# A change to a kernel

A Trainium2 kernel in raw Bass. Each change is traced through the code before it is run; then its result is given, and at the end why.

## The inputs

From the reference program:

~~~python
D_MODEL = 1024
BATCH = 1
SEQ = 1024
DEPTH = 2
N_A = DEPTH // 2
N_B = DEPTH - N_A
RET_HEADS = 4
RET_QK_DIM = D_MODEL // RET_HEADS
RET_V_DIM = 2 * D_MODEL // RET_HEADS
RET_CHUNK = 128
ROPE_BASE = 10000.0
RET_IN_WIDTH = 2 * RET_HEADS * RET_QK_DIM + 2 * RET_HEADS * RET_V_DIM
FOX_HEADS = 16
FOX_HEAD_DIM = D_MODEL // FOX_HEADS
Q_BLOCK = 128
FORGET_BIAS_CENTER = 2.0
D_FF = 4 * D_MODEL
EPS = 1e-6
MAX_POS_OFFSET = 4096
kernel_name = "yoco_retention_forgetting_attention_adaln"
_drawn_inputs = setup_inputs
def setup_inputs(seed: int = 0) -> dict:
    key = jax.random.key(seed)
    ks = jax.random.split(key, 24)
    f32 = jnp.float32
    D = D_MODEL
    def w(k, shape, fan_in, s=1.0):
        return jax.random.normal(k, shape, f32) * (s * fan_in ** -0.5)
    def gain(k, shape):
        return 1.0 + 0.02 * jax.random.normal(k, shape, f32)
    x = jax.random.normal(ks[0], (BATCH, SEQ, D), f32)
    c = jax.random.normal(ks[1], (BATCH, D), f32)
    offset = jax.random.randint(ks[2], (BATCH, 1), 0, MAX_POS_OFFSET, dtype=jnp.int32)
    positions = offset + jnp.arange(SEQ, dtype=jnp.int32)[None, :]
    return {
        "x": x,
        "c": c,
        "positions": positions,
        "norm_mix_gain": gain(ks[3], (DEPTH, D)),
        "norm_mlp_gain": gain(ks[4], (DEPTH, D)),
        "w_ada": w(ks[5], (DEPTH, D, 6 * D), D, 0.5),
        "b_ada": 0.02 * jax.random.normal(ks[6], (DEPTH, 6 * D), f32),
        "w_mlp_in": w(ks[7], (DEPTH, D, D_FF), D),
        "w_mlp_out": w(ks[8], (DEPTH, D_FF, D), D_FF),
        "ret_w_in": w(ks[9], (N_A, D, RET_IN_WIDTH), D),
        "ret_norm_gain": gain(ks[10], (N_A, RET_HEADS, RET_V_DIM)),
        "ret_w_out": w(ks[11], (N_A, RET_HEADS * RET_V_DIM, D), RET_HEADS * RET_V_DIM),
        "kv_norm_gain": gain(ks[12], (D,)),
        "kv_w_ada": w(ks[13], (D, 2 * D), D, 0.5),
        "kv_b_ada": 0.02 * jax.random.normal(ks[14], (2 * D,), f32),
        "kv_w": w(ks[15], (D, 2 * D + FOX_HEADS), D),
        "forget_bias": FORGET_BIAS_CENTER + 0.1 * jax.random.normal(ks[16], (FOX_HEADS,), f32),
        "k_norm_gain": gain(ks[17], (FOX_HEAD_DIM,)),
        "fox_w_in": w(ks[18], (N_B, D, 2 * D), D),
        "q_norm_gain": gain(ks[19], (N_B, FOX_HEAD_DIM)),
        "fox_w_out": w(ks[20], (N_B, D, D), D),
    }
def setup_inputs(seed=0):
    import zlib
    import numpy as np
    out = dict(_drawn_inputs(seed))
    spreads = {}
    factors = {'norm_mix_gain': 7.494,
     'norm_mlp_gain': 4.746,
     'ret_norm_gain': 8.0,
     'kv_norm_gain': 31.413,
     'kv_b_ada': 8.0,
     'forget_bias': 8.0,
     'k_norm_gain': 32.922,
     'q_norm_gain': 32.906}
    for name, (base, spread) in spreads.items():
        noise = np.random.default_rng([zlib.crc32(name.encode()), seed]).standard_normal(out[name].shape)
        drawn = base * np.exp(spread * noise) if base else spread * noise
        out[name] = __import__('jax').numpy.asarray(drawn.astype(out[name].dtype))
    for name, factor in factors.items():
        out[name] = (out[name] * factor).astype(out[name].dtype)
    return out
~~~

## The kernel

This version passes the check below. Parts that the changes do not touch are left out, as marked.

~~~python
from contextlib import ExitStack
import numpy as np
import concourse.bass as bass
from concourse import mybir
ALU = mybir.AluOpType
ACT = mybir.ActivationFunctionType
AX = mybir.AxisListType
F32 = mybir.dt.float32
F32R = mybir.dt.float32r
BF16 = mybir.dt.bfloat16
I32 = mybir.dt.int32
P = 128
D = 1024
S = 1024
KT = D // P
HALF = 512
RET_HEADS = 4
RET_DK = D // RET_HEADS
RET_DV = 2 * D // RET_HEADS
VT = RET_DV // P
FOX_HEADS = 16
# ... lines 22 to 29 left out
W_FOX = 80
W_MLP1 = 84
A_QK, A_V, A_G, A_MLP0 = 8, 24, 40, 56
A_FK, A_FV, A_FF, A_FQ, A_OG, A_MLP1, A_OUT = 88, 96, 104, 105, 113, 121, 153
D_RET, D_MLP0, D_FOX, D_MLP1, D_END = 0, 32, 96, 112, 176
Z_RET, Z_MLP0, Z_FOX, Z_MLP1 = 0, 32, 64, 80
# ... lines 36 to 38 left out
ADA0, ADA1, ADAKV = 0, 48, 96
class Tally:
    def __init__(self, sem):
        self.sem, self.n, self.run = sem, 0, 0
# ... lines 43 to 55 left out
def build(nc, x, vec_a, vec_b, forget_bias, positions, w_ada, kv_w_ada, w_mlp_in, w_mlp_out, ret_w_in,
          ret_w_out, kv_w, fox_w_in, fox_w_out, ret_decay, out):
    with ExitStack() as ctx:
        def sem(name):
            return ctx.enter_context(nc.semaphore(name))
        def sb(name, shape, dt=F32):
            return ctx.enter_context(nc.sbuf_tensor(name, shape, dt))
        def region(nbytes, *layouts):
# ... lines 64 to 66 left out
                    sets.append([scope.enter_context(nc.sbuf_tensor(n, s, d)) for n, s, d in layout])
                    assert nc.sbuf_base - base <= nbytes + 64, (layout[0][0], nc.sbuf_base - base)
# ... lines 69 to 82 stand in the diff
            32 * 1024,
            [("z_hi", [P, 4, S], F32R), ("z_lo", [P, 4, S], F32R)],
            [("stage", [P, 6, S], F32), ("cosT", [P, S], F32), ("sinT", [P, S], F32)],
# ... lines 86 to 89 left out
        misc = sb("misc", [P, 5, S])
        low_tiles = sb("low_tiles", [P, 2, S])
        ident = sb("ident", [P, P])
# ... lines 93 to 95 left out
        ident_b = sb("ident_b", [P, P], BF16)
        mask_b = sb("mask_b", [P, P], BF16)
        ada = sb("ada", [P, 112])
        bias_a = sb("bias_a", [P, 112])
        vec = sb("vec", [P, 67])
# ... lines 101 to 109 stand in the diff
        rows_a, rows_b = low_tiles[0:112, 1, 0:P], low_tiles[0:67, 1, P:2 * P]
        wf_raw = low_tiles[:, 1, 2 * P:3 * P].rearrange("p (k n) -> p k n", n=FOX_HEADS)
        relu_out = misc[:, 2:4, :]
        sq_out = misc[:, 0:2, :]
        ada_raw = misc[:, 0:2, :]
        ada_acc = misc[:, 2, :]
        y_ret = misc[:, 0:2, :].rearrange("p a (b n) -> p (a b) n", n=HALF)
        y_sq = misc[:, 2, :].rearrange("p (b n) -> p b n", n=HALF)
# ... lines 118 to 126 stand in the diff
        bank = [ps[:, b // 2, b % 2, :] for b in range(8)]
        ada_ps = bank[6]
        stat_ps = pair[0]
        def scratch(name, shape):
            return nc.dram_tensor(name, shape, F32, kind="Internal").ap()
# ... lines 132 to 142 stand in the diff
        w_loaded = [sem(f"w_loaded{i}") for i in range(2)]
# ... lines 144 to 147 left out
        a_full, a_free = sem("a_full"), sem("a_free")
        d_full, d_free = sem("d_full"), sem("d_free")
# ... lines 150 to 161 left out
        hn_done = sem("hn_done")
        z_ready, z_hi_done, z_lo_done = sem("z_ready"), sem("z_hi_done"), sem("z_lo_done")
# ... lines 164 to 167 left out
        ysq_added, yvar_full, yvar_ready, yrstd_done = (
# ... lines 169 to 196 stand in the diff
            return t[:, slot, k * 256 + u * P:k * 256 + (u + 1) * P]
        def out_part(t, slot, m, k):
# ... lines 199 to 206 left out
        def _(sp):
            sp.dma_start(rows_a, vec_a).then_inc(small_loaded, 16)
# ... lines 209 to 258 left out
            sp.dma_start(wf_raw, in_w(kv_w)[:, :, 2 * D:2 * D + FOX_HEADS]).then_inc(wf_loaded, 16)
            for base, w in ((W_FK, kv_w), (W_FQ, fox_w_in)):
# ... lines 261 to 269 stand in the diff
                sp.dma_start(out[t * P:(t + 1) * P, :], out_stage[:, t, :]).then_inc(out_done, 16)
            sp.wait_ge(out_done, 16 * 8)
        @block.gpsimd
        def _(pool):
            nc.gpsimd.memset(ident[:], 0.0).then_inc(const_step, 1)
            nc.gpsimd.memset(ident_b[:], 0.0).then_inc(const_step, 1)
            nc.gpsimd.memset(mask_b[:], 0.0).then_inc(const_step, 1)
# ... lines 277 to 286 left out
            def wait_run(waited, value):
                pool.wait_ge(const_ready, 3)
                pool.wait_ge(waited, value)
            def spill(slot, dst, waited, value):
                wait_run(waited, value)
                pool.dma_start(dst, stage[:, slot, :]).then_inc(stage_dma[slot], 16)
            def v_tiles(dst, unit):
                return dst.rearrange("(b p) n -> p b n", p=P)[:, :, bass.ds(unit * P, P)]
# ... lines 295 to 321 left out
            def load_head(h):
                def tokens(src, first, hf):
                    return src[bass.ds(first, 2), :, hf * HALF:(hf + 1) * HALF].rearrange("a p n -> p a n")
                for hf in range(2):
# ... lines 326 to 331 left out
                    pool.dma_start(rv[:, 4 * hf:4 * hf + 4, :], rows).then_inc(ret_loaded[hf], 16)
# ... lines 333 to 339 left out
            with pool.Fori(1, RET_HEADS) as h:
                wait_run(att_done, h)
                load_head(h)
                wait_run(y_used, h * 8)
# ... lines 344 to 364 stand in the diff
                for j in range(4):
                    spill(j, og_s[bass.ds(i * 4 + j, 1)].rearrange("a p n -> p (a n)"),
# ... lines 367 to 400 stand in the diff
            def prep(p, slot, first=False):
                act.wait_ge(w_loaded[slot], (p // 2) * 16 + 16 if isinstance(p, int) else p * 8 + (16 - 8 * slot))
                if not first:
                    act.wait_ge(w_begun, p)
                nc.scalar.activation(w_hi[:, slot, :], w_raw[:, slot, :], ACT.Copy).then_inc(hi_done, 1)
# ... lines 406 to 513 left out
            def head_norm_phase(trips, w_base, a_base, slot_base, u_base):
                def evac_head(i, j):
                    evac(i * 4 + a_base, j, (a_base + j) % 2, i * 16 + slot_base)
                def head_squares(i, j):
                    act.wait_ge(a_free, i * 4 + (a_base + j + 1))
                    act.wait_ge(hn_done, i * 4 + (u_base + j + 1))
                    nc.scalar.activation(stage[:, T_SLOT + j % 2, :], stage[:, j, :], ACT.Square)\
                      .then_inc(hsq_ready, 1)
                def head_root(i, j):
                    t = stage[:, T_SLOT + j % 2, :]
                    act.wait_ge(hsum_full, i * 4 + (u_base + j + 1))
# ... lines 525 to 530 stand in the diff
                        evac_head(i, j)
                        head_squares(i, j)
                    prep(i * 2 + (w_base + 2), 0)
                    evac_head(i, 2)
# ... lines 535 to 544 stand in the diff
            head_norm_phase(2, W_FK, A_FK, E_FK, 0)
            act.wait_ge(wf_zero, 2)
            act.wait_ge(wf_loaded, 16)
            nc.scalar.activation(wf_hi[:, :, 0:FOX_HEADS], wf_raw, ACT.Copy).then_inc(wf_hi_done, 1)
            in_phase(2, W_FV, A_FV, E_FV, 0)
            act.wait_ge(a_full, A_FF + 1)
            nc.scalar.activation(misc[0:FOX_HEADS, 0, :], pair[A_FF % 2][0:FOX_HEADS, :], ACT.Identity,
                                 bias=f_bias[:, 0:1]).then_inc(a_free, 1)
            h_high(3, ADA1, old_h_used=A_FQ)
            act.wait_ge(f_abs, 1)
            nc.scalar.activation(misc[0:FOX_HEADS, 1, :], misc[0:FOX_HEADS, 1, :], ACT.Exp, scale=-1.0)\
              .then_inc(f_exp, 1)
# ... lines 557 to 599 stand in the diff
            mlp(7, W_MLP1, A_MLP1, ZR_MLP1, last=True)
            for t in range(8):
                act.wait_ge(a_full, A_OUT + t + 1)
                nc.scalar.activation(out_stage[:, t, :], pair[(A_OUT + t) % 2], ACT.Copy).then_inc(a_free, 1)
        @block.vector
        def _(dve):
            step = Tally(dve_step)
            TT, TS, STT = nc.vector.tensor_tensor, nc.vector.tensor_scalar, nc.vector.scalar_tensor_tensor
# ... lines 608 to 610 left out
            def prep(p, slot):
                dve.wait_ge(hi_done, p + 1)
                TT(w_lo[:, slot, :], w_raw[:, slot, :], w_hi[:, slot, :].bitcast(F32), ALU.subtract)\
                    .then_inc(lo_done, 1)
# ... lines 615 to 636 left out
            def normed(b, after_two=None):
                def low(k):
                    dve.wait_ge(h_hi_done, 8 * b + k + 1)
                    TT(h_lo[:, k, :], stage[:, 2 + k % 2, :], h_hi[:, k, :].bitcast(F32), ALU.subtract)\
                        .then_inc(h_lo_done, 1)
                for k in range(KT):
                    TT(stage[:, k % 2, :], xT[:, k, :], rstd, ALU.mult).then_inc(xn_ready, 1)
                    if k == 1 and after_two:
                        after_two()
                    if k:
# ... lines 647 to 654 stand in the diff
            chain(nc.vector.memset(mean_all[:], 1.0 / D))
            dve.wait_ge(vec_ps, 2)
            nc.vector.tensor_copy(bias_a[:], bank[7][:, 0:112]).then_inc(vec_sb, 1)
            nc.vector.tensor_copy(vec[:], bank[7][:, 128:195]).then_inc(vec_sb, 1)
            dve.wait_ge(vec_sb, 2)
            TWO_PI = 2 * np.pi
            c1 = 6.28125
# ... lines 662 to 734 left out
            def add_job(job, m, gate, src=None):
                dve.wait_ge(d_full, job + (m + 1))
                STT(out=xT[:, m, :], in0=pair[2 + m % 2] if src is None else src, scalar=ada[:, gate + m:gate + m + 1],
                    in1=xT[:, m, :], op0=ALU.mult, op1=ALU.add).then_inc(d_free, 1)
# ... lines 739 to 742 left out
                def scores(n):
                    hf, b, q0, w = blocks[n]
                    dve.wait_ge(score_full, h * NB + (n + 1))
                    TT(rs[:, n % 2, 0:w], bank[4 + n % 2][:, 0:w], rdec[:, q0 - P * b:q0 - P * b + w], ALU.mult)\
                        .then_inc(score_done, 1)
# ... lines 748 to 759 left out
                def z_low(hf, v):
                    cols = slice(hf * HALF, (hf + 1) * HALF)
                    n = h * 8 + (4 * hf + v + 1)
                    dve.wait_ge(z_hi_done, n)
                    TT(z_lo[:, v, cols], z_ret[:, v % 2, :], z_hi[:, v, cols].bitcast(F32), ALU.subtract)\
                        .then_inc(z_lo_done, 1)
# ... lines 766 to 797 left out
                    def low(j):
                        dve.wait_ge(z_hi_done, s * 4 + (z_base + j + 1))
                        dve.wait_ge(z_ready, s * 4 + (ready_base + j + 1))
                        TT(z_lo[:, j, :], sq_out[:, j % 2, :], z_hi[:, j, :].bitcast(F32), ALU.subtract)\
                            .then_inc(z_lo_done, 1)
# ... lines 803 to 827 left out
            def head_norms(trips, w_base, a_base, u_base, gain_at):
                def apply(u, j):
# ... lines 830 to 840 stand in the diff
            for t in (wf_hi, wf_lo):
# ... lines 842 to 844 left out
            TT(wf_lo[:, :, 0:H16], wf_raw, wf_hi[:, :, 0:H16].bitcast(F32), ALU.subtract).then_inc(wf_lo_done, 1)
            dve.wait_ge(hn_done, 10)
# ... lines 847 to 856 left out
            f_val, f_soft, f_one = (misc[0:H16, n, :] for n in (0, 1, 2))
            dve.wait_ge(a_free, A_FF + 1)
            STT(out=f_soft, in0=f_val, scalar=-1.0, in1=f_val, op0=ALU.mult, op1=ALU.max).then_inc(f_abs, 1)
            nc.vector.memset(f_one, 1.0)
# ... lines 861 to 868 stand in the diff
            head_norms(2, W_FQ, A_FQ, 8, QG)
# ... lines 870 to 928 stand in the diff
        def _(pe):
            MM = nc.tensor.matmul
            def split_product(outs, hi, lo, b_hi, b_lo, k, last_k, begin, end):
                first, last = k == 0, k == last_k
                for hf in range(2):
                    cols = slice(hf * HALF, (hf + 1) * HALF)
# ... lines 935 to 970 left out
            def out_job(p, slot, m, d_job):
                if m % 4 == 0:
                    pe.wait_ge(lo_done, p + 1)
                pe.wait_ge(d_free, d_job + m)
                outs = (bank[4 + 2 * (m % 2)], bank[5 + 2 * (m % 2)])
                for k in range(4):
                    split_product(outs, out_part(w_hi, slot, m % 4, k), out_part(w_lo, slot, m % 4, k), z_hi, z_lo,
                                  k, 3, w_begun if (m % 4 == 0 and k == 0) else None, d_full)
# ... lines 979 to 1177 left out
            with pe.Fori(0, 2) as i:
# ... lines 1179 to 1250 stand in the diff
                pe.wait_ge(a_free, A_OUT + t - 1)
                for f in range(KT):
                    if t == 0:
                        pe.wait_ge(d_free, D_END - 8 + f + 2)
                    m = nc.tensor.transpose(pair[(A_OUT + t) % 2][:, f * P:(f + 1) * P], xT[:, f, t * P:(t + 1) * P],
                                            ident[:])
                m.then_inc(a_full, 1)
# ... lines 1258 to 1290 left out
~~~

## The check

Each version is built for the chip and then run in the instruction-level simulator with its race detector on. The run must end, and the outputs must be finite and agree with the reference within bounds. A version can fail by a data race, a semaphore race, a deadlock, NaN or inf, wrong values, a read of memory that it has not written, or a refusal by the build. The simulator fills memory that was never written with NaN and refuses most reads of bytes that still belong to an earlier tile.

## Change 1, to the kernel above

~~~diff
--- before.py
+++ after.py
@@ -69,14 +69,14 @@
             sb(f"region_of_{layouts[0][0][0]}", [P, nbytes // 4])
             return sets
         xT = sb("xT", [P, KT, S])
-        ((h_hi, h_lo), (rq, rk, rv, rg, rdec, rs), (fq, fk, fv, fog, pt1, probs_short), (out_stage,),
+        ((h_hi, h_lo), (rq, rk, rv, rg, rdec, rs), (q1, k1, q2, k2, fv, fog), (out_stage,),
          (ada_first,)) = region(
             64 * 1024,
             [("h_hi", [P, KT, S], F32R), ("h_lo", [P, KT, S], F32R)],
             [("rq", [P, 2, S], F32), ("rk", [P, 2, S], F32), ("rv", [P, 8, RET_DV], F32),
              ("rg", [P, VT, S], F32), ("rdec", [P, S], F32), ("rs", [P, 2, HALF], F32)],
-            [("fq", [P, 2, 2, S], F32), ("fk", [P, 2, 2, S], F32), ("fv", [P, 2, 8, P], F32),
-             ("fog", [P, S], F32), ("pt1", [P, 8, HALF], F32), ("probs_short", [P, 2, HALF], F32)],
+            [("q1", [P, 3, S], F32R), ("k1", [P, 3, S], F32R), ("q2", [P, 3, S], F32R), ("k2", [P, 3, S], F32R),
+             ("fv", [P, 2, 8, P], F32), ("fog", [P, S], F32)],
             [("out_stage", [P, 8, S], F32)],
             [("ada_first", [P, 2 * KT, S], F32)])
         (z_hi, z_lo), (stage, cosT, sinT), (_, wf_hi, wf_lo) = region(
@@ -101,9 +101,8 @@
         c_act = sb("c_act", [P, KT])
         mod = sb("mod", [P, 5, KT])
         gain_now = sb("gain_now", [P, VT])
-        neg_max = sb("neg_max", [P, 4])
-        row_sum = sb("row_sum", [P, 4])
-        inv_sum = sb("inv_sum", [P, 4])
+        neg_max = sb("neg_max", [P, 8])
+        max_split = sb("max_split", [P, 16])
         x_sums = sb("x_sums", [P, 8])
         f_bias = sb("f_bias", [FOX_HEADS, 1])
         rstd = low_tiles[:, 0, :]
@@ -118,9 +117,13 @@
         z_ret = misc[:, 3, :].rearrange("p (b n) -> p b n", n=HALF)
         rstd_ret = misc[:, 4, 0:HALF]
         y_acc = misc[:, 4, HALF:S]
-        probs_long = misc[:, 0:2, :]
-        pt0 = [t.rearrange("p a (b n) -> p (a b) n", n=HALF) for t in (misc[:, 2:4, :], low_tiles[:])]
+        probs = misc[:, 0:4, :].rearrange("p a (b n) -> p (a b) n", n=HALF)
         y_fox = misc[:, 4, :]
+        qk_hi = misc[:, 3:5, :].bitcast(F32R)
+        log_sum = low_tiles[:, 0, :].rearrange("p (b n) -> p b n", n=HALF)
+        max_rows = low_tiles[0:16, 1, 0:P]
+        f_hi_row, f_lo_row, plus_row = (misc[0:FOX_HEADS, n, :] for n in (1, 0, 2))
+        minus_row = low_tiles[0:FOX_HEADS, 1, :]
         MIX0_G, MLP_G, KV_G, RET_G, C_AT, KG, QG, FREQ = 0, 16, 32, 40, 56, 64, 65, 66
         ps = ctx.enter_context(nc.psum_tensor("ps", [P, 4, 2, HALF], F32))
         pair = [ps[:, b, :, :].rearrange("p a n -> p (a n)") for b in range(4)]
@@ -132,11 +135,11 @@
         qk_s = scratch("qk_s", (16, P, S))
         g_s = scratch("g_s", (16, P, S))
         v_s = scratch("v_s", (S, 2 * D))
-        fk_s = scratch("fk_s", (8, P, S))
-        fq_s = scratch("fq_s", (8, P, S))
+        fk_hi_s, fk_lo_s = scratch("fk_hi_s", (8, P, S)), scratch("fk_lo_s", (8, P, S))
+        fq_hi_s, fq_lo_s = scratch("fq_hi_s", (8, P, S)), scratch("fq_lo_s", (8, P, S))
         og_s = scratch("og_s", (8, P, S))
         fv_s = scratch("fv_s", (S, D))
-        fc_s = scratch("fc_s", (2, FOX_HEADS, 2, S))
+        gate_k_s, gate_q_s = scratch("gate_k_s", (FOX_HEADS, 6, S)), scratch("gate_q_s", (FOX_HEADS, 4, S))
         const_step, const_ready = sem("const_step"), sem("const_ready")
         small_loaded, pos_loaded, wf_loaded = sem("small_loaded"), sem("pos_loaded"), sem("wf_loaded")
         stage_dma = [sem(f"stage_dma{i}") for i in range(8)]
@@ -169,28 +172,25 @@
             sem("ysq_added"), sem("yvar_full"), sem("yvar_ready"), sem("yrstd_done"))
         wf_hi_done, wf_lo_done, wf_zero = sem("wf_hi_done"), sem("wf_lo_done"), sem("wf_zero")
         f_exp, f_abs, f_ln, f_cum, f_saved = sem("f_exp"), sem("f_abs"), sem("f_ln"), sem("f_cum"), sem("f_saved")
-        fox_qk_loaded = [sem(f"fox_qk_loaded{i}") for i in range(2)]
+        f_hi_done, f_lo_done = sem("f_hi_done"), sem("f_lo_done")
+        qk_hi_done, qk_lo_done = sem("qk_hi_done"), sem("qk_lo_done")
+        qk_hi_saved = [sem(f"qk_hi_saved{i}") for i in range(2)]
+        fox_qk_loaded = [sem(f"fox_qk_loaded{i}") for i in range(3)]
         fox_v_loaded = [sem(f"fox_v_loaded{i}") for i in range(2)]
         og_loaded = sem("og_loaded")
-        logit_full, max_done, exp_done, inv_done, norm_done = (
-            [sem(f"{length}_{what}") for length in ("short", "long")]
-            for what in ("logit_full", "max_done", "exp_done", "inv_done", "norm_done"))
-        pt_full, pt_copied = sem("pt_full"), sem("pt_copied")
-        pv_full, pv_read = sem("pv_full"), sem("pv_read")
+        s_full, s_read, max_split_done, max_loaded = (
+            sem("s_full"), sem("s_read"), sem("max_split_done"), sem("max_loaded"))
+        st_full, exp_done, pv_done = sem("st_full"), sem("exp_done"), sem("pv_done")
+        log_done, inv_done, y_read, y_gated = sem("log_done"), sem("inv_done"), sem("y_read"), sem("y_gated")
+        ones_set = sem("ones_set")
         out_done = sem("out_done")
         blocks = [(hf, b, max(P * b, HALF * hf), HALF * (hf + 1) - max(P * b, HALF * hf))
                   for hf in range(2) for b in range(4 * hf + 4)]
         NB = len(blocks)
-        fox_steps = [st for r in range(4) for st in ((0, r), (1, 4 + r))] + \
-                    [st for r in range(4) for st in ((1, r), (0, 4 + r))]
-        fox_values = [(1, 1, 4), (0, 0, 7), (1, 0, 7), (0, 1, 4)]
-        fox_values_after = [7, 6, 14, 15]
-        def logit_ps(n):
-            return bank[6] if n % 2 == 0 else pair[n // 2 % 2]
-        def pt_ps(n):
-            return bank[5] if n % 2 == 0 else pair[2]
-        def probs(n):
-            return (probs_short if n % 2 == 0 else probs_long)[:, n // 2 % 2, :]
+        fox_blocks = [(hf, b, max(P * b, HALF * hf), HALF * (hf + 1) - max(P * b, HALF * hf))
+                      for hf in (1, 0) for b in range(4 * hf + 4)]
+        NF = len(fox_blocks)
+        HF1 = 8
         def in_w(w):
             return w.rearrange("(k p) n -> p k n", p=P)
         def in_part(t, slot, u, k):
@@ -261,9 +261,16 @@
                 with sp.Fori(0, 4) as i:
                     for j in range(2):
                         load_pair(i * 2 + (base + j), j, in_pair(w, i * 512 + 256 * j))
-            with sp.Fori(0, 2) as g:
+            def save_max(h):
+                sp.wait_ge(s_read, h * 9 + 9)
+                for n in range(2):
+                    row = q2[68 + n:69 + n, h % 3, :].bitcast(F32)
+                    sp.dma_start(row, max_rows[8 * n:8 * n + 8, :]).then_inc(max_loaded, 16)
+            for g in range(2):
                 for j in range(2):
                     load_pair(g * 2 + (W_FOX + j), j, out_pair(fox_w_out, g * 512, j))
+                for h in range(9) if g == 0 else range(9, FOX_HEADS):
+                    save_max(h)
             mlp_loads(W_MLP1, 1)
             for t in range(8):
                 sp.wait_ge(a_free, A_OUT + t + 1)
@@ -344,21 +351,25 @@
                 load_gate(h)
             sum_squares(1)
             sum_squares(2)
-            with pool.Fori(0, 2) as i:
-                for j in range(4):
-                    spill(j, fk_s[bass.ds(i * 4 + j, 1)].rearrange("a p n -> p (a n)"),
-                          hn_done, i * 4 + (j + 3))
+            def spill_heads(hi_s, lo_s, u_base):
+                with pool.Fori(0, 2) as i:
+                    for j in range(4):
+                        wait_run(qk_hi_done, i * 4 + (u_base + j + 1))
+                        pool.dma_start(hi_s[bass.ds(i * 4 + j, 1)].rearrange("a p n -> p (a n)"),
+                                       qk_hi[:, j % 2, :].bitcast(F32)).then_inc(qk_hi_saved[j % 2], 16)
+                        spill(j, lo_s[bass.ds(i * 4 + j, 1)].rearrange("a p n -> p (a n)"),
+                              qk_lo_done, i * 4 + (u_base + j + 1))
+            spill_heads(fk_hi_s, fk_lo_s, 0)
             with pool.Fori(0, 2) as i:
                 for j in range(4):
                     spill_v(T_SLOT + j % 2, v_tiles(fv_s, i * 4 + j), i * 4 + (16 + j + 1))
-            pool.wait_ge(f_cum, 2)
-            for side, rows in enumerate(((0, 2), (2, 1))):
-                for n, row in enumerate(rows):
-                    pool.dma_start(fc_s[side, :, n, :], misc[0:FOX_HEADS, row, :]).then_inc(f_saved, 16)
-            with pool.Fori(0, 2) as i:
-                for j in range(4):
-                    spill(j, fq_s[bass.ds(i * 4 + j, 1)].rearrange("a p n -> p (a n)"),
-                          hn_done, i * 4 + (8 + j + 3))
+            pool.wait_ge(f_lo_done, 2)
+            for dst, at, row in ((gate_k_s, 0, f_hi_row), (gate_k_s, 1, f_lo_row), (gate_k_s, 2, plus_row),
+                                 (gate_k_s, 3, plus_row), (gate_k_s, 4, plus_row), (gate_k_s, 5, plus_row),
+                                 (gate_q_s, 0, minus_row), (gate_q_s, 1, minus_row), (gate_q_s, 2, f_hi_row),
+                                 (gate_q_s, 3, f_lo_row)):
+                pool.dma_start(dst[:, at, :], row).then_inc(f_saved, 16)
+            spill_heads(fq_hi_s, fq_lo_s, 8)
             for j in range(4):
                 pool.wait_ge(stage_dma[j], E_OG)
             with pool.Fori(0, 2) as i:
@@ -367,34 +378,40 @@
                           a_free, i * 4 + (A_OG + j + 1))
             for j in range(2):
                 pool.wait_ge(stage_dma[T_SLOT + j], T_FQ)
-            pool.wait_ge(f_saved, 64)
+            pool.wait_ge(f_saved, 160)
             pool.wait_ge(a_full, A_MLP1)
-            def load_fox(pr, par):
-                def head_rows(src):
-                    return src[bass.ds(pr, 1)].rearrange("a (h p) n -> p (a h) n", p=64)
-                def gate_rows(side):
-                    return fc_s[side, bass.ds(pr * 2, 2), :, :].rearrange("h r n -> r h n")
-                done = fox_qk_loaded[par]
-                pool.dma_start(fq[0:64, par, :, :], head_rows(fq_s)).then_inc(done, 16)
-                pool.dma_start(fk[0:64, par, :, :], head_rows(fk_s)).then_inc(done, 16)
-                pool.dma_start(fq[64:66, par, :, :], gate_rows(0)).then_inc(done, 16)
-                pool.dma_start(fk[64:66, par, :, :], gate_rows(1)).then_inc(done, 16)
-                pool.dma_start(fv[:, par, :, :], v_tiles(fv_s, pr)).then_inc(fox_v_loaded[par], 16)
+            def load_qk(h):
+                def head(src):
+                    return src[h // 2, h % 2 * 64:h % 2 * 64 + 64, :]
+                slot, done = h % 3, fox_qk_loaded[h % 3]
+                for dst, src in ((q1[0:64], head(fq_lo_s)), (q1[64:128], head(fq_hi_s)),
+                                 (k1[0:64], head(fk_hi_s)), (k1[64:128], head(fk_lo_s)),
+                                 (q2[0:64], head(fq_hi_s)), (k2[0:64], head(fk_hi_s)),
+                                 (q2[64:68], gate_q_s[h]), (k2[64:70], gate_k_s[h])):
+                    pool.dma_start(dst[:, slot, :].bitcast(F32), src).then_inc(done, 16)
+            def load_v(h):
+                at = h % 2 * 64
+                rows = fv_s.rearrange("(b p) n -> p b n", p=P)[:, :, h * 64:h * 64 + 64]
+                pool.dma_start(fv[:, h % 2, :, at:at + 64], rows).then_inc(fox_v_loaded[h % 2], 16)
             def load_og(pr):
-                pool.dma_start(fog[:], og_s[bass.ds(pr, 1)].rearrange("a p n -> p (a n)")).then_inc(og_loaded, 16)
-            load_fox(0, 0)
-            load_fox(1, 1)
+                pool.dma_start(fog[:], og_s[pr]).then_inc(og_loaded, 16)
+            load_qk(0)
+            for h in range(2):
+                load_v(h)
+                load_qk(h + 1)
             for j in range(4):
                 pool.wait_ge(stage_dma[j], E_OG + 32)
             load_og(0)
-            with pool.Fori(0, 3) as i:
-                for par in range(2):
-                    wait_run(pv_read, i * 8 + (par * 4 + 6))
-                    load_og(i + i + (par + 1))
-                    wait_run(pv_full, i * 8 + (par * 4 + 4))
-                    load_fox(i * 2 + (par + 2), par)
-            pool.wait_ge(pv_read, 30)
-            load_og(7)
+            for h in range(FOX_HEADS):
+                if h + 3 < FOX_HEADS:
+                    wait_run(st_full, h * NF + NF)
+                    load_qk(h + 3)
+                if h + 2 < FOX_HEADS:
+                    wait_run(pv_done, h * NF + NF)
+                    load_v(h + 2)
+                if h % 2 and h + 1 < FOX_HEADS:
+                    wait_run(y_gated, h * 2 + 2)
+                    load_og(h // 2 + 1)
             sum_squares(3)
         @block.scalar
         def _(act):
@@ -525,6 +542,11 @@
                     nc.scalar.activation(t, pair[2 + j % 2], ACT.Ln, bias=EPS).then_inc(hvar_ready, 1)
                     act.wait_ge(hvar_ready, i * 4 + (u_base + j + 1))
                     nc.scalar.activation(t, t, ACT.Exp, scale=-0.5).then_inc(hrstd_done, 1)
+                def head_high(i, j):
+                    act.wait_ge(hn_done, i * 4 + (u_base + j + 3))
+                    act.wait_ge(qk_lo_done, i * 4 + (u_base + max(j - 1, 0)))
+                    act.wait_ge(qk_hi_saved[j % 2], i * 32 + (u_base * 8 + j // 2 * 16))
+                    nc.scalar.activation(qk_hi[:, j % 2, :], stage[:, j, :], ACT.Copy).then_inc(qk_hi_done, 1)
                 with act.Fori(0, trips) as i:
                     prep(i * 2 + (w_base + 1), 1)
                     for j in range(2):
@@ -535,10 +557,14 @@
                     head_root(i, 0)
                     head_root(i, 1)
                     head_squares(i, 2)
+                    head_high(i, 0)
+                    head_high(i, 1)
                     evac_head(i, 3)
                     head_squares(i, 3)
                     head_root(i, 2)
                     head_root(i, 3)
+                    head_high(i, 2)
+                    head_high(i, 3)
             squares(2, lambda k: (d_free, D_FOX - 8 + k + 2))
             root(2)
             h_high(2, ADAKV)
@@ -557,43 +583,48 @@
             act.wait_ge(f_exp, 1)
             nc.scalar.activation(misc[0:FOX_HEADS, 1, :], misc[0:FOX_HEADS, 1, :], ACT.Ln, bias=1.0)\
               .then_inc(f_ln, 1)
+            act.wait_ge(f_cum, 1)
+            nc.scalar.activation(f_hi_row.bitcast(F32R), misc[0:FOX_HEADS, 0, :], ACT.Copy).then_inc(f_hi_done, 1)
             for j in range(2):
                 act.wait_ge(stage_dma[T_SLOT + j], T_FQ)
             head_norm_phase(2, W_FQ, A_FQ, E_FQ, 8)
             in_phase(2, W_OG, A_OG, E_OG, 16, ACT.Sigmoid)
-            def pt_copy(pr16, n):
-                hd, blk = fox_steps[n]
-                dst = (pt0[hd], pt1)[blk // 4][:, 0:blk + 1, (blk % 4) * P:(blk % 4 + 1) * P]
-                act.wait_ge(pt_full, pr16 + (n + 1))
-                nc.scalar.activation(dst, pt_ps(n).rearrange("p (b n) -> p b n", n=P)[:, 0:blk + 1, :], ACT.Copy)\
-                  .then_inc(pt_copied, 1)
-            with act.Fori(0, 2) as g:
-                with act.Fori(0, 2) as pp:
-                    for par in range(2):
-                        pr16 = g * 64 + pp * 32 + par * 16
-                        def exps(n):
-                            w = P * (fox_steps[n][1] + 1)
-                            act.wait_ge(max_done[n % 2], g * 32 + pp * 16 + (par * 8 + n // 2 + 1))
-                            nc.scalar.activation(probs(n)[:, 0:w], logit_ps(n)[:, 0:w], ACT.Exp,
-                                                 bias=neg_max[:, n % 4:n % 4 + 1],
-                                                 accum_out=row_sum[:, n % 4:n % 4 + 1]).then_inc(exp_done[n % 2], 1)
-                        exps(0)
-                        exps(1)
-                        for short in range(0, 14, 2):
-                            pt_copy(pr16, short)
-                            exps(short + 3)
-                            exps(short + 2)
-                            pt_copy(pr16, short + 1)
-                        pt_copy(pr16, 14)
-                        pt_copy(pr16, 15)
-                        for hf in range(2):
-                            act.wait_ge(pv_read, g * 16 + pp * 8 + (4 * par + hf + 5))
-                            nc.scalar.activation(
-                                z_hi[:, bass.ds(pp * 2 + par, 1), hf * HALF:(hf + 1) * HALF]
-                                .rearrange("p a n -> p (a n)"),
-                                y_fox[:, hf * HALF:(hf + 1) * HALF], ACT.Copy).then_inc(z_hi_done, 1)
-                prep(g * 2 + (W_FOX + 1), 1)
-                prep(g * 2 + (W_FOX + 2), 0)
+            def exps(h, n):
+                e, w = h * NF + n, fox_blocks[n][3]
+                act.wait_ge(st_full, e + 1)
+                if e >= 8:
+                    act.wait_ge(pv_done, e - 7)
+                nc.scalar.activation(probs[:, e % 8, 0:w], bank[4 + e % 2][:, 0:w], ACT.Exp).then_inc(exp_done, 1)
+            def inverse_sum(h, n):
+                sums = slice(64 - 64 * (h % 2), 128 - 64 * (h % 2))
+                v = h * 2 + n
+                act.wait_ge(pv_done, h * NF + (HF1, NF)[n])
+                if v >= 2:
+                    act.wait_ge(y_read, v - 1)
+                nc.scalar.activation(log_sum[sums, n, :], bank[6 + n][sums, :], ACT.Ln).then_inc(log_done, 1)
+                act.wait_ge(log_done, v + 1)
+                nc.scalar.activation(log_sum[sums, n, :], log_sum[sums, n, :], ACT.Exp, scale=-1.0).then_inc(inv_done, 1)
+            def z_high(pr, n):
+                cols = slice(HALF * (1 - n), HALF * (2 - n))
+                act.wait_ge(y_gated, pr * 4 + n + 3)
+                nc.scalar.activation(z_hi[:, pr % 4, cols], y_fox[:, cols], ACT.Copy).then_inc(z_hi_done, 1)
+            for h in range(FOX_HEADS):
+                for n in range(NF):
+                    exps(h, n)
+                    if n == 1 and h % 8:
+                        inverse_sum(h - 1, 1)
+                    if n == 10:
+                        inverse_sum(h, 0)
+                    if n == 5 and h % 2 == 0 and h % 8:
+                        z_high(h // 2 - 1, 0)
+                        z_high(h // 2 - 1, 1)
+                if h % 8 == 7:
+                    g = h // 8
+                    inverse_sum(h, 1)
+                    z_high(h // 2, 0)
+                    z_high(h // 2, 1)
+                    prep(g * 2 + (W_FOX + 1), 1)
+                    prep(g * 2 + (W_FOX + 2), 0)
             squares(3, lambda k: (d_free, D_MLP1 - 8 + k + 2))
             root(3)
             h_high(4, ADA1 + 24)
@@ -647,8 +678,7 @@
                         low(k - 1)
                 low(KT - 1)
             nc.vector.memset(one_col[:], 1.0).then_inc(d_free, 1)
-            nc.vector.memset(neg_max[:, 0:2], 0.0).then_inc(hn_done, 2)
-            nc.vector.memset(neg_max[:, 2:4], 0.0).then_inc(pv_read, 2)
+            nc.vector.memset(neg_max[:], 0.0).then_inc(hn_done, 2)
             chain(nc.vector.memset(mean_head[:], 0.0))
             nc.vector.memset(mean_head[0:64, 0:64], 1.0 / FOX_DH)
             nc.vector.memset(mean_head[64:128, 64:128], 1.0 / FOX_DH)
@@ -830,11 +860,18 @@
                     dve.wait_ge(hrstd_done, u + (j + 1))
                     STT(out=stage[:, j, :], in0=stage[:, j, :], scalar=vec[:, gain_at:gain_at + 1],
                         in1=stage[:, T_SLOT + j % 2, :], op0=ALU.mult, op1=ALU.mult).then_inc(hn_done, 1)
+                def low(u, j):
+                    dve.wait_ge(qk_hi_done, u + (j + 1))
+                    TT(stage[:, j, :], stage[:, j, :], qk_hi[:, j % 2, :].bitcast(F32), ALU.subtract)\
+                        .then_inc(qk_lo_done, 1)
                 with dve.Fori(0, trips) as i:
                     prep(i * 2 + (w_base + 1), 1)
                     prep(i * 2 + (w_base + 2), 0)
-                    for j in range(4):
+                    for j in (0, 2):
                         apply(i * 4 + u_base, j)
+                        apply(i * 4 + u_base, j + 1)
+                        low(i * 4 + u_base, j)
+                        low(i * 4 + u_base, j + 1)
             norm(2, 2, ADAKV + 8, KV_G)
             head_norms(2, W_FK, A_FK, 0, KG)
             H16 = FOX_HEADS
@@ -861,8 +898,9 @@
             dve.wait_ge(f_ln, 1)
             chain(STT(out=f_soft, in0=f_val, scalar=0.0, in1=f_soft, op0=ALU.min, op1=ALU.subtract))
             nc.vector.tensor_tensor_scan(f_val, f_one, f_soft, 0.0, ALU.mult, ALU.add).then_inc(f_cum, 1)
-            dve.wait_ge(f_cum, 1)
-            TS(f_soft, f_val, -1.0, None, ALU.mult).then_inc(f_cum, 1)
+            nc.vector.memset(minus_row, -1.0).then_inc(f_lo_done, 1)
+            dve.wait_ge(f_hi_done, 1)
+            TT(f_lo_row, f_val, f_hi_row, ALU.subtract).then_inc(f_lo_done, 1)
             chain(TS(vec[:, QG:QG + 1], vec[:, QG:QG + 1], float(FOX_DH) ** -0.5, None, ALU.mult))
             for j in range(2):
                 dve.wait_ge(stage_dma[T_SLOT + j], T_FQ)
@@ -870,59 +908,71 @@
             with dve.Fori(0, 2) as i:
                 for j in (0, 2):
                     prep(i * 2 + (W_OG + j // 2 + 1), (j // 2 + 1) % 2)
-            with dve.Fori(0, 2) as g:
-                with dve.Fori(0, 2) as pp:
-                    for par in range(2):
-                        pr4 = g * 16 + pp * 8 + par * 4
-                        pr = g * 4 + pp * 2 + par
-                        def row_max(n):
-                            dve.wait_ge(logit_full[n % 2], pr * 8 + (n // 2 + 1))
-                            w = P * (fox_steps[n][1] + 1)
-                            nc.vector.tensor_reduce(neg_max[:, n % 4:n % 4 + 1], logit_ps(n)[:, 0:w],
-                                                    AX.X, ALU.max, negate=True).then_inc(max_done[n % 2], 1)
-                        def scale_probs(n):
-                            dve.wait_ge(exp_done[n % 2], pr * 8 + (n // 2 + 1))
-                            w = P * (fox_steps[n][1] + 1)
-                            inv = inv_sum[:, n % 4:n % 4 + 1]
-                            nc.vector.reciprocal(inv, row_sum[:, n % 4:n % 4 + 1]).then_inc(inv_done[n % 2], 1)
-                            dve.wait_ge(inv_done[n % 2], pr * 8 + (n // 2 + 1))
-                            TS(probs(n)[:, 0:w], probs(n)[:, 0:w], inv, None, ALU.mult).then_inc(norm_done[n % 2], 1)
-                        def y_gate(n):
-                            hd, grp, src = fox_values[n]
-                            mine, cols = slice(64 * hd, 64 * hd + 64), slice(grp * HALF, (grp + 1) * HALF)
-                            dve.wait_ge(pv_full, pr4 + (n + 1))
-                            ins = TT(y_fox[mine, cols], bank[src][mine, :], fog[mine, cols], ALU.mult)
-                            ins.then_inc(pv_read, 1)
-                        def z_half(hf):
-                            dve.wait_ge(pv_read, pr4 + (5 + hf))
-                            dve.wait_ge(z_hi_done, pr * 2 + (Z_FOX + hf + 1))
-                            kt, cols = bass.ds(pp * 2 + par, 1), slice(hf * HALF, (hf + 1) * HALF)
-                            TT(z_lo[:, kt, cols].rearrange("p a n -> p (a n)"), y_fox[:, cols],
-                               z_hi[:, kt, cols].rearrange("p a n -> p (a n)").bitcast(F32), ALU.subtract)\
-                                .then_inc(z_lo_done, 1)
-                        row_max(0)
-                        row_max(1)
-                        scale_probs(0)
-                        scale_probs(1)
-                        for short in range(2, 16, 2):
-                            row_max(short + 1)
-                            row_max(short)
-                            scale_probs(short + 1)
-                            scale_probs(short)
-                            if short == 8:
-                                dve.wait_ge(og_loaded, pr * 16 + 16)
-                                y_gate(0)
-                        y_gate(1)
-                        y_gate(2)
-                        z_half(0)
-                        y_gate(3)
-                        z_half(1)
-                for m in range(8):
-                    if m == 0:
-                        prep(g * 2 + (W_FOX + 1), 1)
-                    if m == 4:
-                        prep(g * 2 + (W_FOX + 2), 0)
-                    add_job(g * 8 + D_FOX, m, ADA1 + 16)
+            def row_max(h, t):
+                dve.wait_ge(s_full, h * 9 + t + 1)
+                i = 7 - t
+                nc.vector.tensor_reduce(neg_max[:, i:i + 1], pair[(h * 9 + t) % 2][:, 0:P * (i + 1)],
+                                        AX.X, ALU.max, negate=True).then_inc(s_read, 1)
+            def split_max(h):
+                dve.wait_ge(s_read, h * 9 + 8)
+                nc.vector.tensor_copy(max_split[:, 0:8].bitcast(F32R), neg_max[:]).then_inc(max_split_done, 1)
+                dve.wait_ge(max_split_done, h * 2 + 1)
+                TT(max_split[:, 8:16], neg_max[:], max_split[:, 0:8], ALU.subtract).then_inc(max_split_done, 1)
+            def copy_max(h):
+                dve.wait_ge(s_full, h * 9 + 9)
+                nc.vector.tensor_copy(max_rows, pair[(h * 9 + 8) % 2][0:16, 0:P]).then_inc(s_read, 1)
+            def scores(h):
+                for t in range(8):
+                    row_max(h, t)
+                split_max(h)
+                copy_max(h)
+            def y_gate(h, n):
+                cols = slice(HALF * (1 - n), HALF * (2 - n))
+                mine, sums = (slice(64 * p, 64 * p + 64) for p in (h % 2, 1 - h % 2))
+                v = h * 2 + n
+                dve.wait_ge(inv_done, v + 1)
+                if h % 2 == 0 and h:
+                    dve.wait_ge(z_lo_done, Z_FOX + h - 1 + n)
+                TT(y_fox[mine, cols], bank[6 + n][mine, :], log_sum[sums, n, :], ALU.mult).then_inc(y_read, 1)
+                if h % 2 == 0 and n == 0:
+                    dve.wait_ge(og_loaded, h * 8 + 16)
+                dve.wait_ge(y_read, v + 1)
+                TT(y_fox[mine, cols], y_fox[mine, cols], fog[mine, cols], ALU.mult).then_inc(y_gated, 1)
+            def z_low(pr, n):
+                cols = slice(HALF * (1 - n), HALF * (2 - n))
+                dve.wait_ge(z_hi_done, Z_FOX + pr * 2 + n + 1)
+                TT(z_lo[:, pr % 4, cols], y_fox[:, cols], z_hi[:, pr % 4, cols].bitcast(F32), ALU.subtract)\
+                    .then_inc(z_lo_done, 1)
+            dve.wait_ge(a_full, A_MLP1)
+            nc.vector.memset(fv[:, 0, :, 64:128], 1.0).then_inc(ones_set, 1)
+            nc.vector.memset(fv[:, 1, :, 0:64], 1.0).then_inc(ones_set, 1)
+            scores(0)
+            for h in range(FOX_HEADS):
+                if h + 1 < FOX_HEADS:
+                    for t in range(4):
+                        row_max(h + 1, t)
+                if h % 8:
+                    y_gate(h - 1, 1)
+                if h + 1 < FOX_HEADS:
+                    for t in range(4, 8):
+                        row_max(h + 1, t)
+                    split_max(h + 1)
+                    copy_max(h + 1)
+                if h % 2 == 0 and h % 8:
+                    z_low(h // 2 - 1, 0)
+                    z_low(h // 2 - 1, 1)
+                y_gate(h, 0)
+                if h % 8 == 7:
+                    g = h // 8
+                    y_gate(h, 1)
+                    z_low(h // 2, 0)
+                    z_low(h // 2, 1)
+                    for m in range(8):
+                        if m == 0:
+                            prep(g * 2 + (W_FOX + 1), 1)
+                        if m == 4:
+                            prep(g * 2 + (W_FOX + 2), 0)
+                        add_job(g * 8 + D_FOX, m, ADA1 + 16)
             norm(3, 4, ADA1 + 32, MLP_G + 8)
             mlp(7, W_MLP1, A_MLP1, D_MLP1, Z_MLP1, ZR_MLP1, ADA1 + 40, last=True)
         @block.tensor
@@ -1179,72 +1229,72 @@
                 in_body(i, W_OG, A_OG)
             pe.wait_ge(a_free, A_MLP1)
             pe.wait_ge(hvar_ready, 16)
-            with pe.Fori(0, 2) as g:
-                with pe.Fori(0, 2) as pp:
-                    for par in range(2):
-                        pr16 = g * 64 + pp * 32 + par * 16
-                        pr8 = g * 32 + pp * 16 + par * 8
-                        pr4 = g * 16 + pp * 8 + par * 4
-                        pe.wait_ge(d_free, g * 8 + (D_FOX + 1))
-                        pe.wait_ge(fox_qk_loaded[par], g * 128 + pp * 64 + 64)
-                        def logits(n):
-                            hd, i = fox_steps[n]
-                            w = P * (i + 1)
-                            last = n - 2 if n % 2 == 0 else n - 4
-                            if last >= 0:
-                                pe.wait_ge(exp_done[n % 2], pr8 + (last // 2 + 1))
-                            dst = logit_ps(n)
-                            q = fq[0:66, par, hd, i * P:(i + 1) * P]
-                            if w > HALF:
-                                MM(dst[:, 0:HALF], q, fk[0:66, par, hd, 0:HALF], start=True, stop=True)
-                            c0 = HALF * (i // 4)
-                            MM(dst[:, c0:w], q, fk[0:66, par, hd, c0:w], start=True, stop=False)
-                            MM(dst[:, w - P:w], ident_b[:], mask_b[:], start=False, stop=True)\
-                                .then_inc(logit_full[n % 2], 1)
-                        def transposes(n):
-                            pe.wait_ge(norm_done[n % 2], pr8 + (n // 2 + 1))
-                            if n:
-                                pe.wait_ge(pt_copied, pr16 + n)
-                            if n in (1, 9):
-                                pe.wait_ge(pv_read, pr4 + (2 if n == 1 else 3))
-                            for b in range(fox_steps[n][1] + 1):
-                                m = nc.tensor.transpose(pt_ps(n)[:, b * P:(b + 1) * P],
-                                                        probs(n)[:, b * P:(b + 1) * P], ident[:])
-                            m.then_inc(pt_full, 1)
-                        def values(n):
-                            hd, grp, dst = fox_values[n]
-                            if n == 0:
-                                pe.wait_ge(fox_v_loaded[par], g * 32 + pp * 16 + 16)
-                            pe.wait_ge(pt_copied, pr16 + (fox_values_after[n] + 1))
-                            pe.wait_ge(pv_read, pr4 + (2 if n < 2 else 4))
-                            pt = (pt0[hd], pt1)[grp]
-                            nb = 4 * grp + 4
-                            for b in range(nb):
-                                c = max(0, P * (b - 4 * grp))
-                                m = MM(bank[dst][:, c:HALF], fv[:, par, b, :], pt[:, b, c:HALF],
-                                       start=b == 0, stop=b == nb - 1)
-                            m.then_inc(pv_full, 1)
-                        logits(0)
-                        logits(1)
-                        logits(3)
-                        for rnd in range(8):
-                            short, long = 2 * rnd, 2 * rnd + 1
-                            transposes(short)
-                            if rnd < 7:
-                                logits(short + 2)
-                            transposes(long)
-                            if rnd < 6:
-                                logits(long + 4)
-                            if rnd == 3:
-                                values(0)
-                            if rnd == 6:
-                                values(1)
-                        values(2)
-                        values(3)
-                pe.wait_ge(pv_read, g * 16 + 18)
-                out_two_jobs(g * 2 + W_FOX, 0, g * 8 + D_FOX, g * 8 + Z_FOX, 2)
-                for m in range(2, 8):
-                    out_job(g * 2 + (W_FOX + m // 4), m // 4, m, g * 8 + D_FOX)
+            pe.wait_ge(ones_set, 2)
+            def score_tile(h, t):
+                job, slot, i = h * 9 + t, h % 3, 7 - t
+                if t == 0:
+                    pe.wait_ge(fox_qk_loaded[slot], 128 * (h // 3 + 1))
+                if job >= 2:
+                    pe.wait_ge(s_read, job - 1)
+                dst, mine, w = pair[job % 2], slice(i * P, (i + 1) * P), P * (i + 1)
+                chunks = [(c, min(w, c + HALF)) for c in range(0, w, HALF)]
+                for c0, c1 in chunks:
+                    MM(dst[:, c0:c1], q1[:, slot, mine], k1[:, slot, c0:c1], start=True, stop=False)
+                for c0, c1 in chunks:
+                    MM(dst[:, c0:c1], q2[0:68, slot, mine], k2[0:68, slot, c0:c1], start=False, stop=c1 < w)
+                MM(dst[:, w - P:w], ident_b[:], mask_b[:], start=False, stop=True).then_inc(s_full, 1)
+            def max_transpose(h):
+                pe.wait_ge(max_split_done, h * 2 + 2)
+                pe.wait_ge(s_read, h * 9 + 7)
+                nc.tensor.transpose(pair[(h * 9 + 8) % 2][0:16, 0:P], max_split[:], ident[:]).then_inc(s_full, 1)
+            def logits(h, n):
+                hf, b, q0, w = fox_blocks[n]
+                e, slot = h * NF + n, h % 3
+                if n == 0:
+                    pe.wait_ge(max_loaded, 32 * (h + 1))
+                if e >= 2:
+                    pe.wait_ge(exp_done, e - 1)
+                dst, keys, cols = bank[4 + e % 2][:, 0:w], slice(b * P, (b + 1) * P), slice(q0, q0 + w)
+                on_edge = b >= 4 * hf
+                MM(dst, k1[:, slot, keys], q1[:, slot, cols], start=True, stop=False)
+                m = MM(dst, k2[0:70, slot, keys], q2[0:70, slot, cols], start=False, stop=not on_edge)
+                if on_edge:
+                    m = MM(dst[:, 0:P], mask_b[:], ident_b[:], start=False, stop=True)
+                m.then_inc(st_full, 1)
+            def values(h, n):
+                hf, b, q0, w = fox_blocks[n]
+                e, v = h * NF + n, h * 2 + 1 - hf
+                pe.wait_ge(exp_done, e + 1)
+                if n == 0:
+                    pe.wait_ge(fox_v_loaded[h % 2], 16 * (h // 2 + 1))
+                if b == 0 and v >= 2:
+                    pe.wait_ge(y_read, v - 1)
+                MM(bank[7 - hf][:, HALF - w:HALF], fv[:, h % 2, b, :], probs[:, e % 8, 0:w],
+                   start=b == 0, stop=b == 4 * hf + 3).then_inc(pv_done, 1)
+            for t in range(8):
+                score_tile(0, t)
+            max_transpose(0)
+            for h in range(FOX_HEADS):
+                if h % 8 == 0:
+                    pe.wait_ge(d_free, h + (D_FOX + 1))
+                logits(h, 0)
+                for n in range(NF):
+                    if n + 1 < NF:
+                        logits(h, n + 1)
+                    if h + 1 < FOX_HEADS:
+                        if n < 4:
+                            score_tile(h + 1, 2 * n)
+                            score_tile(h + 1, 2 * n + 1)
+                        if n == 5:
+                            max_transpose(h + 1)
+                    values(h, n)
+                if h % 8 == 7:
+                    g = h // 8
+                    pe.wait_ge(exp_done, h * NF + NF)
+                    pe.wait_ge(y_read, h * 2 + 2)
+                    out_two_jobs(g * 2 + W_FOX, 0, g * 8 + D_FOX, g * 8 + Z_FOX, 2)
+                    for m in range(2, 8):
+                        out_job(g * 2 + (W_FOX + m // 4), m // 4, m, g * 8 + D_FOX)
             norm_sums(3)
             mlp(8, W_MLP1, A_MLP1, D_MLP1, Z_MLP1, 32)
             for t in range(8):
~~~

### Trace

1. Hunks in order.
- Region: fq/fk/pt1/probs_short become q1, k1, q2, k2 ([P,3,S], F32R), fv and fog.
- Statistics: neg_max is [P,8]; max_split is added; row_sum and inv_sum go.
- Aliases: probs is misc 0:4, qk_hi is misc 3:5, log_sum is low_tiles 0, max_rows and minus_row lie in low_tiles 1.
- DRAM: hi and lo scratches for fk and fq, plus gate_k_s and gate_q_s.
- Semaphores: qk_hi_done, qk_lo_done, qk_hi_saved[2], s_*, st_full, pv_done, y_* and others.
- SP: save_max between weight loads.
- Pool: spill_heads, ten gate DMAs, unrolled load_qk/load_v/load_og.
- ACT: head_high, f_hi, new exps, inverse_sum, z_high.
- DVE: seed increments, low, f_lo, row_max, split_max, y_gate, z_low, ones.
- PE: score tiles, max transpose, transposed logits, values.

2. Space: four [P,3,S] fp32 tiles are 48 KiB, fv 8 KiB and fog 4 KiB. That is 60 KiB inside the 64 KiB region.

3. Gate algebra. k2 rows 64..69 are f_hi, f_lo, 1, 1, 1, 1; q2 rows 64..67 are -1, -1, f_hi, f_lo. The product is f_q - f_k. Rows 68 and 69 carry the split negative maximum times 1. `score_tile` uses 68 rows, so the unwritten maximum rows are not read there. q1·k1 gives lo·hi + hi·lo, and rows 0:64 of q2 and k2 give hi·hi. The transposed mask `MM(dst[:, 0:P], mask_b[:], ident_b[:])` falls on columns q0..q0+127 = P*b, the diagonal.

4. Score jobs. Nine per head alternate pair 0 and 1. Job 0 and job 1 need no wait. Job 9 (head 1, t=0) waits `s_read` 8, so job 7 has been read. The transpose of head 1 is job 17 and waits `s_read` 16, so job 15 has been read. Can copy_max(1) overwrite max_rows while save_max(0) reads it? max_transpose(1) follows logits(0,0) on PE, which waits `max_loaded` 32, and copy_max(1) waits for that transpose. It closes.

5. Probabilities. e=8 reuses slot 0 and waits `pv_done` 1. Logit e waits `exp_done` e-1, so bank 4 + e%2 is free. Values for v=2 (head 1, bank 6) wait `y_read` 1. The start matmul has w=512 in both halves and later blocks write HALF-w:HALF. The ones in fv columns 64:128 (even head) put sums on partitions 64:128, which is what `sums` names. y_gate mixes PSUM `mine` with SBUF `sums`; the hang rule of the Trainium skill's "VectorE: DVE Perf Modes" needs two SBUF tensor inputs, so this is outside it. The second multiply has both inputs at `mine`.

6. Deadlock trial, head 2. PE tiles (3,2) and (3,3) need row_max(3,0) and row_max(3,1), which DVE does first. Then y_gate(1,1) needs inverse_sum(1,1), which ACT issues after exps(2,1); logits(2,1) comes before the tiles. Tile (3,6) needs row_max(3,4) after that gate. z_low(0) needs z_high at n=5, whose logit PE issues at n=4. y_gate(2,0) needs `og_loaded` 32, issued after `y_gated` 4. At head 7, SP saves maxima up to 8 before waiting for weight slots, and scores(8) are finished before the gate output jobs. No cycle appears.

7. fog and y_fox. load_og(1) waits `y_gated` 4, all reads of heads 0 and 1. y_gate at h=2, n=0 waits `z_lo_done` Z_FOX+1, the first half of pair 0. Both close. Output jobs wait `exp_done` 96 and `y_read` 16 before banks 4 to 7 are rewritten. The inner waits of out_two_jobs are left out.

8. qk_hi spills. Pool issues `pool.dma_start(hi_s..., qk_hi[:, j % 2, :].bitcast(F32)).then_inc(qk_hi_saved[j % 2], 16)`. Each slot gets 2 DMAs a trip and 2 trips a phase: 64 after fk, 128 after fq. head_high waits `i * 32 + (u_base * 8 + j // 2 * 16)`. For fq, i=0, j=0 this is 64, so all fk hi DMAs of that slot are confirmed. The last trip gives i=1, j=2 and 3: 32+64+16 = 112. The final DMA of each slot, for units 6 and 7, would need 128.

9. Who waits for 128? Before load_qk, Pool waits `stage_dma[j]` E_OG, which covers lo spills; `stage_dma[T_SLOT + j]` T_FQ, which covers fv_s; `f_saved` 160; and `a_full` A_MLP1. None is qk_hi_saved. wait_run tests const_ready and its own argument. PE waits a_free, hvar_ready and ones_set; ACT and DVE have no wait on it either in the attention section. So no printed wait names the last hi DMA of either slot.

10. What those DMAs touch. They write fq_hi_s[6] and [7], which load_qk(12..15) reads from DRAM on the same queue. They read misc rows 3 and 4. exps(0,6) writes probs slot 6, that is misc row 3, and y_gate(0,0) writes y_fox, misc row 4. The chain from st_full back to fox_qk_loaded reaches Pool's issue of the hi DMA, not its completion.

11. Does the later lo spill order them? For unit 6, hi is followed by lo on stage_dma[2], and E_OG is awaited. The Trainium skill's "DMA: Bandwidth & Descriptors" states that two DMAs on one queue are not ordered and that the full completion semaphore is the author's ordering. The same page says a semaphore write is strongly ordered after earlier writes of that SDMA engine, so with both on 16 engines the chip would probably have the bytes landed. That is an argument about timing on silicon; a detector that goes by each DMA's own semaphore sees two unordered accesses. How the detector treats one queue is not stated.

12. Remaining places. ten gate DMAs give 160, matching the wait. hn_done keeps its 2 seeds, and head_high's j+3 matches. qk_lo_done u_base+max(j-1,0) frees slot j%2. minus_row lies over wf_raw, but both readers finish earlier. max_rows [8,128] into a [1,1024] row has equal element counts and order; whether the builder wants equal shapes is not shown.

13. Ranking. The hi spill of units 6 and 7 lacks any completion wait while misc row 3 is rewritten by exps(0,6) and fq_hi_s is read back. It is met at the first head, on any schedule that is judged by semaphores. The other new accesses close. The forecast is a data race; the main doubt is whether same-queue DMA order is credited through the awaited lo spill.

Verdict before the run: it fails with a data race (chance of passing: 38 in 100).

### Result

The version passed the check. It also gave the right result on a Trainium2 chip.

## Why change 1 passed

A near version failed with a data race:

~~~text
RaceCondition: Single-core race (core 0)
WRITE(misc) without proper synchronization with prior op READ(misc) which is DVE instruction #793, but this WRITE is only synchronized with DVE instructions through #791.
Prior Instruction I-4321 : DVE TensorTensor wait:S[z_hi_done]>=65 out=[dt.float32r@z_lo_set+512:[[4096, 128], [1, 512]]] in=[dt.float32@misc_set+4608:[[5120, 128], [1, 512]], dt.float32@z_hi_set+512:[[4096, 128], [1, 512]]] op=AluOpType.subtract  update:S[z_lo_done]++1
[cut]
~~~

From that version to this one:

~~~diff
--- before.py
+++ after.py
@@ -932,4 +932,6 @@
                 v = h * 2 + n
                 dve.wait_ge(inv_done, v + 1)
+                if h % 2 == 0 and h:
+                    dve.wait_ge(z_lo_done, Z_FOX + h - 1 + n)
                 TT(y_fox[mine, cols], bank[6 + n][mine, :], log_sum[sums, n, :], ALU.mult).then_inc(y_read, 1)
                 if h % 2 == 0 and n == 0:
~~~

The closest reuse is row 4 of `misc`, `y_fox`. `z_low(0, 0)` reads its upper half, and the next pair's `y_gate(2, 0)` overwrites partitions 0 to 63 of those columns. Both are DVE instructions. The checker does not take their order on one engine as proof that the read has finished.

`dve.wait_ge(z_lo_done, Z_FOX + h - 1 + n)` supplies the proof. At h=2, n=0 it asks for 64+2-1+0 = 65, the value that `z_low(0, 0)` produces; h=2, n=1 asks for 66. After the first group, h=8, n=0 asks for 71, which `z_low(3, 0)` produces. That subtract itself waits for `z_hi_done`, so ACT's read of `y_fox` is covered as well.

The near version lacks only this wait. Its prior instruction waits `z_hi_done` >= 65 and reads `misc_set+4608`, that is 4*1024+512: `z_low(0, 0)`. The message does not print the writer; it is likely the first multiply of `y_gate(2, 0)`, synchronised with DVE through #791 while the read is #793. The deciding rule, that a DVE overwrite must be synchronised with an earlier DVE read of the same bytes, comes from the message. What the near version does on a chip was not run.

The trace in hindsight. Step 7 closed the place that mattered, with the right count. Steps 11 and 13 went wrong over the hi spills of units 6 and 7. `qk_hi_saved` does reach 128 with no printed wait for it, as steps 8 and 9 count, but each hi DMA is followed on Pool by `spill(j, lo_s...)`, and Pool later passes `pool.wait_ge(stage_dma[j], E_OG)`.

"DMA: Bandwidth & Descriptors" says that on SWDGE all 16 engines post the increment, and that each increment is a strongly ordered write landing after every earlier write of that engine. The full count of the later lo DMA therefore covers the earlier hi DMA. The last sentence of step 10 is wrong for the same reason: Pool passes that wait before `load_qk`, so the chain through `fox_qk_loaded` reaches the completion of the hi DMA and not only its issue. Step 11 cited this rule, then called it an argument about timing; it is an ordering statement. The step assumed that a detector credits only a DMA's own semaphore, which nothing printed says. The pass shows no race was reported there; that the checker credits exactly this path is likely, not shown.

To carry over. When a rewritten loop reuses one staging row for the next pair, check that the overwrite waits on the last reader's semaphore even on the same DVE queue. For Pool DMAs, check whether an awaited later DMA already covers an earlier one before calling the earlier one unordered.
